# A change to a kernel

A Trainium2 kernel in raw Bass. Each change is traced through the code before it is run; then its result is given, and at the end why.

## The inputs

From the reference program:

~~~python
D_MODEL = 2048
BATCH = 1
SEQ = 256
DEPTH = 1
HEAD_DIM = 128
A_HEADS = 12
DILATED_PATTERNS = ((128, 1), (512, 4), (2048, 16))
B_HEADS = 8
M_HEADS = 4
M_HEAD_DIM = 256
MEM_LEN = 256
A_WIDTH = A_HEADS * HEAD_DIM
B_WIDTH = B_HEADS * HEAD_DIM
M_WIDTH = M_HEADS * M_HEAD_DIM
N_BRANCH = 3
BLK = 128
REL_BUCKETS = 32
REL_MAX_DIST = 2048
EPS = 1e-6
IN_WIDTHS = (A_WIDTH, A_WIDTH, A_WIDTH, A_WIDTH,
             B_WIDTH, B_WIDTH, B_WIDTH, B_WIDTH, B_HEADS,
             M_WIDTH, M_WIDTH, N_BRANCH * D_MODEL)
IN_COLS = 4 * A_WIDTH + 4 * B_WIDTH + B_HEADS + 2 * M_WIDTH + N_BRANCH * D_MODEL
kernel_name = "hybrid_gated_dilated_fox_memory_block"
_drawn_inputs = setup_inputs
def setup_inputs(seed: int = 0) -> dict:
    key = jax.random.key(seed)
    ks = jax.random.split(key, 20)
    f32 = jnp.float32
    def gain(k, shape):
        return 1.0 + 0.02 * jax.random.normal(k, shape, f32)
    return {
        "x": jax.random.normal(ks[0], (BATCH, SEQ, D_MODEL), f32),
        "mem": jax.random.normal(ks[1], (BATCH, MEM_LEN, D_MODEL), f32),
        "norm_g": gain(ks[2], (DEPTH, D_MODEL)),
        "mem_norm_g": gain(ks[3], (DEPTH, D_MODEL)),
        "w_in": jax.random.normal(ks[4], (DEPTH, D_MODEL, IN_COLS), f32) * D_MODEL ** -0.5,
        "b_forget": jnp.linspace(2.0, 6.0, B_HEADS, dtype=f32)[None]
                    + 0.1 * jax.random.normal(ks[5], (DEPTH, B_HEADS), f32),
        "b_gate": 0.02 * jax.random.normal(ks[6], (DEPTH, N_BRANCH, D_MODEL), f32),
        "rel_bias": 0.1 * jax.random.normal(ks[7], (REL_BUCKETS, A_HEADS), f32),
        "q_norm_a": gain(ks[8], (DEPTH, HEAD_DIM)),
        "k_norm_a": gain(ks[9], (DEPTH, HEAD_DIM)),
        "q_norm_b": gain(ks[10], (DEPTH, HEAD_DIM)),
        "k_norm_b": gain(ks[11], (DEPTH, HEAD_DIM)),
        "q_norm_m": gain(ks[12], (DEPTH, M_HEAD_DIM)),
        "k_norm_m": gain(ks[13], (DEPTH, M_HEAD_DIM)),
        "w_mem_kv": jax.random.normal(ks[14], (DEPTH, D_MODEL, 2 * M_WIDTH), f32) * D_MODEL ** -0.5,
        "w_proj_a": jax.random.normal(ks[15], (DEPTH, A_WIDTH, D_MODEL), f32) * A_WIDTH ** -0.5,
        "w_proj_b": jax.random.normal(ks[16], (DEPTH, B_WIDTH, D_MODEL), f32) * B_WIDTH ** -0.5,
        "w_proj_m": jax.random.normal(ks[17], (DEPTH, M_WIDTH, D_MODEL), f32) * M_WIDTH ** -0.5,
        "w_out": jax.random.normal(ks[18], (DEPTH, D_MODEL, D_MODEL), f32) * D_MODEL ** -0.5,
    }
def setup_inputs(seed=0):
    import zlib
    import numpy as np
    out = dict(_drawn_inputs(seed))
    spreads = {}
    factors = {'norm_g': 8.0,
     'mem_norm_g': 8.0,
     'b_gate': 8.0,
     'rel_bias': 8.0,
     'q_norm_a': 8.0,
     'k_norm_a': 8.0,
     'q_norm_b': 8.0,
     'k_norm_b': 8.0,
     'q_norm_m': 8.0,
     'k_norm_m': 8.0}
    for name, (base, spread) in spreads.items():
        noise = np.random.default_rng([zlib.crc32(name.encode()), seed]).standard_normal(out[name].shape)
        drawn = base * np.exp(spread * noise) if base else spread * noise
        out[name] = __import__('jax').numpy.asarray(drawn.astype(out[name].dtype))
    for name, factor in factors.items():
        out[name] = (out[name] * factor).astype(out[name].dtype)
    return out
~~~

## The kernel

This version passes the check below. Parts that the changes do not touch are left out, as marked.

~~~python
import math
import numpy as np
import concourse.bass as bass
from concourse import mybir
from concourse.alu_op_type import AluOpType as ALU
F32 = mybir.dt.float32
F32R = mybir.dt.float32r
ACT = mybir.ActivationFunctionType
AX = mybir.AxisListType
P = 128
D = 2048
S = 256
TT = S // P
KT = D // P
CW = 512
# ... lines 16 to 27 left out
UK = 2
RING = 4
CU = KT // UK
BODY_U = 4 * CU
PROJ_K = (MW // P, AW // P, BW // P)
MERGE_U = 3 * CU + sum(PROJ_K) // UK
M_GROUPS = MW // CW
A_GROUPS = AW // CW
B_GROUPS = BW // CW
AB_GROUPS = A_GROUPS + B_GROUPS
GROUPS = M_GROUPS + AB_GROUPS
LAST_M = M_GROUPS
NCH = D // CW
OZ_M, OZ_A, OZ_B = 0, PROJ_K[0], PROJ_K[0] + PROJ_K[1]
SEG = 3 * P
S_SCORES = 1
S_PV = 14
U_Z = (2, 3)
U_LOGITS = (3, 5)
U_PROBS = (4, 6)
U_OZ = (17, 18)
U_SQ = (10, 18)
U_NORM = (13, 21)
U_TURN = (15, 23)
U_SCALE = 22
U_BIAS = 28
U_CROW = (27, 28)
U_FORGET = (30, 31)
L_TURN = (11, 15)
U_PROBT = 9
U_PCOPY = 14
L_PROBT = 8
L_OZT = 13
L_MERGEDT = 10
U_OZT = 19
U_QSPLIT, U_KSPLIT, U_VSPLIT, U_PSPLIT = 24, 29, 30, 15
M_LATER = 3
U_SPLIT = (26, 27)
U_MERGEDT = 24
# ... lines 67 to 73 stand in the diff
U_MEM_SQ = (11, 12)
U_LAST_MIX, U_LAST_TURN, L_LAST_TURN, U_LAST_SPLIT = (1, 2), 3, 5, (9, 10)
OUT_RUNS = ((0, 0, 12), (1, 0, 12), (0, 12, KT), (1, 12, KT), (2, 0, KT), (3, 0, KT))
OUT_UNITS = [(n, k) for n, k0, k1 in OUT_RUNS for k in range(k0, k1, UK)]
OUT_END = [max(s for s, (m, _) in enumerate(OUT_UNITS) if m == n) + 1 for n in range(D // CW)]
U_RESULT = ((15, 15), (18, 19), (26, 27))
U_STORE = (18, 21, 29)
U_V = (27, 28)
U_GATHER = (14, 17)
U_GATHER_LATER = ((8, 11), (13, 16))
S_BLOCKS = 4
# ... lines 85 to 92 stand in the diff
                PAIR_LOADS.append(("s", 0, 2 * at))
            PAIR_UNITS.append(("s", at, q, len(PAIR_LOADS) - 1))
        else:
            k = PAIR_C + UK * sum(u[0] == "c" and u[1] == at for u in PAIR_UNITS)
            if k % LK == 0:
                PAIR_LOADS.append(("c", at, k))
            PAIR_UNITS.append(("c", at, k, PAIR_LOADS.index(("c", at, k // LK * LK))))
PAIR_LEN = len(PAIR_UNITS)
PAIR_S_END = max(i for i, u in enumerate(PAIR_UNITS) if u[0] == "s") + 1
PAIR_U = PAIR_LEN + CU + sum(PROJ_K) // UK
LOADS = MERGE_U // 2
def pair_load(s):
    return PAIR_UNITS[s][3] if s < PAIR_LEN else len(PAIR_LOADS) + (s - PAIR_LEN) // 2
PAIR_END = [max(s for s in range(PAIR_U) if pair_load(s) == i) for i in range(LOADS)]
def merge_start(m0, n):
    return m0 if fixed(n, 0) else m0 + n * PAIR_U - (PAIR_U - MERGE_U)
def last_use(slot, n):
    return max(x for x in range(n) if x % RING == slot)
def fixed(n, value):
    return isinstance(n, int) and n == value
def hybrid_block(nc, x, mem, norm_g, mem_norm_g, w_in, b_forget, b_gate, rel_bias,
                 q_norm_a, k_norm_a, q_norm_b, k_norm_b, q_norm_m, k_norm_m,
                 w_mem_kv, w_proj_a, w_proj_b, w_proj_m, w_out, consts, onehot, out):
    def sb(name, shape, dt=F32):
        return nc.alloc_sbuf_tensor(name, shape, dt)
    hT = [sb("hT_hi", [P, KT, S], F32R), sb("hT_lo", [P, KT, S], F32R)]
    mT = [sb("mT_hi", [P, KT, S], F32R), sb("mT_lo", [P, KT, S], F32R)]
    ozT = [sb("ozT_hi", [P, sum(PROJ_K), S], F32R), sb("ozT_lo", [P, sum(PROJ_K), S], F32R)]
    raw = sb("w_raw", [P, RING, LK, CW])
    whi = sb("w_hi", [P, RING, UK, CW], F32R)
    wlo = sb("w_lo", [P, RING, UK, CW], F32R)
    group = sb("group", [P, 8 * 1024])
    def part(at, n):
        return group[:, at:at + n]
    qT = part(0, 1024).rearrange("p (t b s) -> p t b s", t=TT, b=4)
    kT = part(1024, 1024).rearrange("p (i t b s) -> p t b i s", i=4, t=TT, b=4)
# ... lines 129 to 142 left out
    gx_rows = part(0, P)[0:KT]
    x_sb = part(2 * D, 2 * D).rearrange("p (t d) -> p t d", t=TT)
    split_q, split_k, split_v, split_p = ([o[:, at:at + 4].rearrange("p k s -> p (k s)") for o in ozT]
                                          for at in (12, 16, 20, 24))
# ... lines 147 to 151 left out
    mem_landed = [part(at, 1024) for at in (2048, 3072, 5120, 3072)]
# ... lines 153 to 155 left out
    gates = [part(at, 1024).rearrange("p (t c) -> p t c", t=TT) for at in (4096, 1024, 2048)]
# ... lines 157 to 170 left out
    vec_rows = sb("vec_rows", [8 + KT, P])
# ... lines 172 to 174 left out
    wf = sb("wf", [P, KT, B_HEADS])
    wf_both = ozT[0][:, 0, 0:KT * 2 * B_HEADS].rearrange("p (k h) -> p k h", k=KT)
# ... lines 177 to 181 left out
    gx = sb("gx", [P, KT])
    gm = sb("gm", [P, KT])
# ... lines 184 to 202 left out
                 for k, n in prob_blocks.items()}
    means_dram = nc.dram_tensor("mem_means", (4, TT, 32), F32, kind="Internal").ap()
    mem_dram = [nc.dram_tensor(f"turned_mem_{c}", (P, 4, 256), F32, kind="Internal").ap() for c in range(4)]
    acc = [[nc.alloc_psum_tensor(f"acc{c}{t}", [P, CW], F32) for t in range(TT)] for c in range(2)]
    side = [nc.alloc_psum_tensor(f"side{i}", [P, CW], F32) for i in range(4)]
    x_banks = side + acc[1] + side[0:2]
    p1, p3, p5, p7 = side
    p2, p4, p6, c22 = acc[0][0], acc[0][1], acc[1][0], acc[1][1]
    def x_bank(k):
        return (acc[1][0] if k == 1 else x_banks[k // 2])[:, k % 2 * S:k % 2 * S + S]
    sem = nc.alloc_semaphore
    load_in = [sem(f"load_in{i}") for i in range(RING)]
    x_in = [sem(f"x_in{i}") for i in range(len(U_X))]
    first_tile_in, first_half_in = [sem(f"first_tile_in{i}") for i in range(UK)], sem("first_half_in")
    g_in, vec_in, rel_in, mem_in = sem("g_in"), sem("vec_in"), sem("rel_in"), [sem(f"mem_in{i}") for i in range(2)]
    ident_in, cst_in = sem("ident_in"), sem("cst_in")
    bf_in, wf_in = sem("bf_in"), sem("wf_in")
    hi_done, lo_done, unit_used = sem("hi_done"), sem("lo_done"), sem("unit_used")
    tail_done = sem("tail_done")
    chunk_taken = sem("chunk_taken")
    scores_done, logits_done, probs_done = sem("scores_done"), sem("logits_done"), sem("probs_done")
    probT_copied, pv_done = sem("probT_copied"), sem("pv_done")
    mq_hi, mq_lo, mk_hi, mk_lo = sem("mq_hi"), sem("mq_lo"), sem("mk_hi"), sem("mk_lo")
    mv_hi, mv_lo, mp_hi, mp_lo = sem("mv_hi"), sem("mv_lo"), sem("mp_hi"), sem("mp_lo")
    inv_done, rden_done, oz_done = sem("inv_done"), sem("rden_done"), sem("oz_done")
    oz_turned, oz_out, oz_in = sem("oz_turned"), sem("oz_out"), sem("oz_in")
    oz_hi, oz_lo = sem("oz_hi"), sem("oz_lo")
    m_turned, m_out, m_in = sem("m_turned"), sem("m_out"), sem("m_in")
    squares, sums, means, roots = sem("squares"), sem("sums"), sem("means"), sem("roots")
    turned, turn_out = sem("turned"), sem("turn_out")
    prob_turned, prob_out, prob_in = sem("prob_turned"), sem("prob_out"), sem("prob_in")
    qT_in, kT_in, q_scaled = sem("qT_in"), sem("kT_in"), sem("q_scaled")
    z_tanh, gains_set = sem("z_tanh"), sem("gains_set")
    bias_in, bias_out, forget_out = sem("bias_in"), sem("bias_out"), sem("forget_out")
    gb_in, gate_tanh = sem("gb_in"), sem("gate_tanh")
    mixed, m_hi, m_lo = sem("mixed"), sem("m_hi"), sem("m_lo")
# ... lines 239 to 245 stand in the diff
        "summ meanm means_out means_in rootm mem_turned mem_out mem_back0 mem_back1 mem_back2 mem_back3 mT_hi mT_lo "
        "fbT fbT_sb fb vb v0 v1 vneg e u ln log1p lf ccol ccol_sb crow_sb crow_out crow_in0 crow_in1 fbias").split()}
    x_v = x.rearrange("b (t p) d -> (b p) t d", p=P)
    mem_v = mem.rearrange("b (t p) d -> (b p) t d", p=P)
    out_v = out.rearrange("b (t p) d -> (b p) t d", p=P)
    x_c = x.rearrange("b (t p) d -> (b p) t d", p=P)
    w_in_v = w_in.rearrange("l (k p) n -> (l p) k n", p=P)
    w_kv_v = w_mem_kv.rearrange("l (k p) n -> (l p) k n", p=P)
    w_pa = w_proj_a.rearrange("l (k p) n -> (l p) k n", p=P)
    w_pb = w_proj_b.rearrange("l (k p) n -> (l p) k n", p=P)
    w_pm = w_proj_m.rearrange("l (k p) n -> (l p) k n", p=P)
    w_o = w_out.rearrange("l (k p) n -> (l p) k n", p=P)
    def body_chunks(kind, b):
        if kind == "m":
            return [(w_in_v[:, :, M0:], b * CW), (w_kv_v, b * CW), (w_kv_v[:, :, MW:], b * CW),
                    (w_in_v[:, :, M0 + MW:], b * CW)]
        if kind == "a":
            return [(w_in_v[:, :, i * AW:], b * CW) for i in range(4)]
        return [(w_in_v[:, :, B0 + i * BW - A_GROUPS * CW:], b * CW) for i in range(4)]
    gate_pair = w_in_v[:, :, G0:G0 + 2 * D].rearrange("p k (g c) -> p k g c", g=2)
    def x_cols(b):
        return slice(X_COLS[b], X_COLS[b + 1])
    block = nc.Block()
    with block as block:
        @block.sync
        def _(sp):
            sp.dma_start(ident, consts[:, 0:P]).then_inc(ident_in, 16)
            sp.dma_start(gx_rows, norm_g.rearrange("l (k p) -> (l k) p", p=P)).then_inc(g_in, 16)
            def load(view, col, k, slot):
                sp.dma_start(raw[:, slot], view[:, k:k + LK, bass.ds(col, CW)]).then_inc(load_in[slot], 16)
            def mem_half(i):
                cols = slice(i * D // 2, (i + 1) * D // 2)
                sp.dma_start(mem_sb[:, :, cols], mem_v[:, :, cols]).then_inc(mem_in[i], 16)
            def sp_x(b):
                sp.dma_start(x_sb[:, :, x_cols(b)], x_v[:, :, x_cols(b)]).then_inc(x_in[b], 16)
            def loads(chunks, u0, before, beside=None):
                i = 0
                for view, col, tiles in chunks:
                    for k in range(0, tiles, LK):
                        slot = i % RING
                        if i >= RING:
                            sp.wait_ge(lo_done, u0 + 2 * (i - RING) + 2)
                        elif before is not None:
                            sp.wait_ge(lo_done, u0 + 2 * (last_use(slot, before) - before) + 2)
                        if before is None and i == 0:
                            sp.dma_start(raw[:, 0, 1], view[:, 1, bass.ds(col, CW)]).then_inc(first_tile_in[1], 16)
                            sp_x(1)
                            sp.dma_start(raw[:, 0, UK:], view[:, UK:LK, bass.ds(col, CW)]).then_inc(load_in[0], 16)
                            sp_x(2)
                        elif before is None and i == 1:
                            sp.dma_start(raw[:, 1, 0:UK], view[:, k:k + UK, bass.ds(col, CW)])\
                              .then_inc(first_half_in, 16)
                            sp.dma_start(raw[:, 1, UK:], view[:, k + UK:k + LK, bass.ds(col, CW)])\
# ... lines 299 to 301 left out
                        else:
                            load(view, col, k, slot)
                        if before is None and i == 3:
                            sp.wait_ge(pre["gx"], 1)
                            mem_half(0)
                        if before is None and i == 5:
                            mem_half(1)
                            sp.dma_start(cst[:, P:], consts[:, P:]).then_inc(cst_in, 16)
                        if beside is not None:
# ... lines 311 to 363 left out
            def body(kind, g, b, u0, before):
# ... lines 365 to 387 left out
                    if not fixed(g, 0):
                        oz_turn(g - 1, i)
                loads([(w, c, KT) for w, c in body_chunks(kind, b)], u0, before, beside)
            body("a", 0, 0, 0, None)
            for b in range(M_GROUPS):
                body("m", b + 1, b, (b + 1) * BODY_U, 2 * CU)
            ab0 = M_GROUPS * BODY_U
            for b in range(1, A_GROUPS):
                body("a", b + M_GROUPS, b, ab0 + b * BODY_U, 2 * CU)
            with sp.Fori(A_GROUPS, AB_GROUPS) as b:
                body("b", b + M_GROUPS, b, ab0 + b * BODY_U, 2 * CU)
            def merge_first(u0):
                views = [(w_in_v[:, :, G0 + i * D:], KT) for i in (2, 0, 1)]
                views += [(w_pm, PROJ_K[0]), (w_pa, PROJ_K[1]), (w_pb, PROJ_K[2])]
                def beside(i):
                    prob_turn("last", GROUPS - 1, i)
                    oz_turn(GROUPS - 1, i)
                loads([(w, 0, tiles) for w, tiles in views], u0, 2 * CU, beside)
            def merge(n, u0):
                c = (n - 1) * CW
                rest = [(w_in_v[:, :, G0 + 2 * D:], KT), (w_pm, PROJ_K[0]), (w_pa, PROJ_K[1]), (w_pb, PROJ_K[2])]
                rest = [(w, k) for w, tiles in rest for k in range(0, tiles, LK)]
                for i in range(LOADS):
                    slot = i % RING
                    if i >= RING:
                        sp.wait_ge(lo_done, u0 + PAIR_END[i - RING] + 1)
                    else:
                        sp.wait_ge(lo_done, u0 + 2 * (last_use(slot, LOADS) - LOADS) + 2)
                    if i >= len(PAIR_LOADS):
                        w, k = rest[i - len(PAIR_LOADS)]
                        load(w[:, :, CW:], c, k, slot)
                    else:
                        kind, gate, k = PAIR_LOADS[i]
                        if kind == "c":
                            load(gate_pair[:, :, gate, CW:], c, k, slot)
                        else:
# ... lines 424 to 430 stand in the diff
            with sp.Fori(1, NCH) as n:
                merge(n, merge_start(m0, n))
            def last_turn(i):
                if i == L_LAST_TURN:
                    sp.wait_ge(m_turned, NCH)
                    spread(turn_dram[2], last_squares, m_out)
                if i == L_LAST_TURN + 1:
                    sp.wait_ge(m_out, 64 * NCH)
                    gather(part(3 * 1024, 1024), turn_dram[2], m_in)
            loads([(w_o[:, k0:k1], n * CW, k1 - k0) for n, k0, k1 in OUT_RUNS], merge_start(m0, NCH), LOADS,
                  last_turn)
        @block.gpsimd
        def _(pool):
            pool.memset(half[:], -0.5).then_inc(pre["half"], 1)
            pool.wait_ge(pre["half"], 1)
            pool.memset(rel[32:33, :], 1.0).then_inc(pre["rel"], 1)
            pool.wait_ge(pre["xT"], 6)
            pool.dma_start(rel[0:32, :], rel_bias).then_inc(rel_in, 16)
            pool.dma_start(oh[:], onehot).then_inc(rel_in, 16)
            for i, (g, n) in enumerate(((q_norm_a, 1), (k_norm_a, 1), (q_norm_b, 1), (k_norm_b, 1),
                                        (q_norm_m, 2), (k_norm_m, 2))):
                row = i if n == 1 else 4 + 2 * (i - 4)
                pool.dma_start(vec_rows[row:row + n], g.rearrange("l (h p) -> (l h) p", p=P)).then_inc(vec_in, 16)
            pool.dma_start(vec_rows[8:], mem_norm_g.rearrange("l (k p) -> (l k) p", p=P)).then_inc(vec_in, 16)
            pool.dma_start(bf[:], b_forget.to_broadcast([P, B_HEADS])).then_inc(bf_in, 16)
            pool.wait_ge(pre["rel"], 1)
            pool.wait_ge(pre["meanx"], 1)
            pool.tensor_tensor(rsx[:, 0:2], msx[:, 0:2], half[:, 0:2], ALU.pow).then_inc(pre["rootx"], 1)
            for i in range(2 * M_GROUPS + 2):
                pool.wait_ge(means, i + 1)
                n = 8 if i < 2 else 4
                pool.tensor_tensor(rs[:, 0:n], ms[:, 0:n], half[:, 0:n], ALU.pow).then_inc(roots, 1)
                if i == 1:
                    pool.wait_ge(pre["meanm"], 1)
                    pool.wait_ge(pre["rootx"], 1)
                    with nc.allow_non_contiguous_dma(reason="256 words, once"):
# ... lines 467 to 478 left out
        def _(act):
            def hi(u0, s, lc, before=BODY_U):
                ld = s // 2
                slot = ld % RING
                if fixed(u0, 0) and s == 0:
                    for j in range(UK):
                        token_hi(j)
                        act.wait_ge(first_tile_in[j], 16)
                        act.activation(whi[:, 0, j], raw[:, 0, j], ACT.Copy)\
# ... lines 488 to 491 left out
                else:
                    act.wait_ge(load_in[slot], 16 * lc[slot] + 16 * (ld // RING + 1))
                if s >= RING:
                    act.wait_ge(unit_used, u0 + s - RING + 1)
                elif not fixed(u0, 0):
                    act.wait_ge(unit_used, u0 + last_use(s, before) - before + 1)
                act.activation(whi[:, s % RING], raw[:, slot, UK * (s % 2):UK * (s % 2) + UK], ACT.Copy)\
# ... lines 499 to 573 left out
            def square(kind, w, c, norm, t):
                act.wait_ge(unit_used, CU * c + CU)
# ... lines 576 to 583 left out
            def z_post(g, t):
                act.wait_ge(unit_used, BODY_U * g + BODY_U)
# ... lines 586 to 662 left out
            def body(kind, g, b, lc, attn):
                u0 = g * BODY_U
                for s in range(BODY_U):
                    if attn is None and 0 < s < CU:
# ... lines 667 to 669 left out
                    if attn is None:
# ... lines 671 to 702 left out
            per = 2 * CU // RING
# ... lines 704 to 712 left out
            merge_l = [len(range(s, LOADS, RING)) for s in range(RING)]
            def merged_split(n, t, u0=None):
                act.wait_ge(m_in, 16 * n + 16)
                if u0 is None:
                    act.wait_ge(unit_used, (LAST_M + 1) * BODY_U)
                else:
                    act.wait_ge(unit_used, u0 + PAIR_S_END)
                dst = mT[0][:, bass.ds(4 * n, 4), t * P:(t + 1) * P].rearrange("p b (i s) -> p b i s", i=4)
                act.activation(dst, oz_landed[:, t], ACT.Copy).then_inc(m_hi, 1)
            def gate_bias(n, col):
                for i, src in enumerate((2, 0, 1)):
                    act.dma_start(gate_b[:, i], b_gate[0, src:src + 1, col].to_broadcast([P, CW])).then_inc(gb_in, 16)
            def gate_tanhs(n, order, i, t):
                act.wait_ge(chunk_taken, 2 * (4 * GROUPS + 6 * n) + 2 * order + t + 1)
                act.activation(gates[i][:, t], gates[i][:, t], ACT.Tanh, scale=0.5).then_inc(gate_tanh, 1)
            def merge_first(attn):
                for s in range(MERGE_U):
                    hi(m0, s, base)
                    if s in U_Z:
                        z_post(attn[1], U_Z.index(s))
                    attention(*attn, s)
                    if s == 7:
                        act.wait_ge(logits_done, 2 * GROUPS)
                        gate_bias(0, slice(0, CW))
                    for i in range(3):
                        for t in range(TT):
                            if s == 8 * i + 11 + t:
                                gate_tanhs(0, i, i, t)
                    if s - 4 in U_TOKEN_SUMS:
                        h = U_TOKEN_SUMS.index(s - 4)
                        act.wait_ge(token_sum, 6 * h + 6)
                        act.activation(token_sums[0][:, h].rearrange("p b k s -> p (b k s)"), part(0, 1024), ACT.Copy)\
                            .then_inc(ts_hi, 1)
            def hi_pair(u0, n, s, lc):
                ld = pair_load(s)
                slot = ld % RING
                act.wait_ge(load_in[slot], 16 * lc[slot] + 16 * (ld // RING + 1))
                if s >= RING:
                    act.wait_ge(unit_used, u0 + s - RING + 1)
                else:
# ... lines 753 to 759 stand in the diff
                    if q == 2:
                        act.wait_ge(t13_done, S_BLOCKS * (n - 1) + j + 1)
                    if q == 3:
                        act.wait_ge(t4_done, S_BLOCKS * (n - 1) + j + 1)
                    first = 0 if q == 2 else 2
                else:
                    first = UK * (s % 2) if s >= PAIR_LEN else PAIR_UNITS[s][2] % LK
                act.activation(whi[:, s % RING], raw[:, slot, first:first + UK], ACT.Copy).then_inc(hi_done, 1)
            def merge(n):
                lc = [base[s] + n * merge_l[s] for s in range(RING)]
                u0 = merge_start(m0, n)
                for s in range(PAIR_U):
                    hi_pair(u0, n, s, lc)
                    if s in U_MERGED_SPLIT:
                        merged_split(n - 1, U_MERGED_SPLIT.index(s), u0)
                    if s == 7:
                        act.wait_ge(chunk_taken, 2 * (4 * GROUPS + 6 * n))
                        gate_bias(n, bass.ds(n * CW, CW))
                    if s == U_FOLD[0]:
                        act.wait_ge(unit_used, u0 + PAIR_S_END)
                        act.wait_ge(chunk_taken, 2 * (4 * GROUPS + 6 * n))
                        act.activation(fold[0], p1[:], ACT.Copy).then_inc(p1_copied, 1)
                    for t in range(TT):
                        if s == U_FOLD[2] + 1 + t:
                            gate_tanhs(n, 0, 1, t)
                        if s == U_FOLD[5 + t] + 2:
                            gate_tanhs(n, 1, 2, t)
                        if s == PAIR_LEN + CU + 3 + t:
                            gate_tanhs(n, 2, 0, t)
            merge_first(("ab", GROUPS - 1, OZ_A + 4 * (AB_GROUPS - 1)))
            with act.Fori(1, NCH) as n:
                merge(n)
            lc = [base[s] + NCH * merge_l[s] for s in range(RING)]
            u0 = merge_start(m0, NCH)
            act.wait_ge(chunk_taken, 2 * (4 * GROUPS + 6 * NCH - 1))
# ... lines 795 to 809 left out
        def _(dve):
            def lo(u0, s):
                if fixed(u0, 0) and s == 0:
                    for j in range(UK):
                        token_lo(j)
                        dve.wait_ge(*((hi_done, 1) if j else (pre["w_hi"], 1)))
                        dve.tensor_tensor(wlo[:, 0, j], raw[:, 0, j], whi[:, 0, j].bitcast(F32), ALU.subtract)\
# ... lines 817 to 819 left out
                dve.tensor_tensor(wlo[:, s % RING], raw[:, (s // 2) % RING, UK * (s % 2):UK * (s % 2) + UK],
                                  whi[:, s % RING].bitcast(F32), ALU.subtract).then_inc(lo_done, 1)
# ... lines 822 to 998 left out
            def beside_first(s):
# ... lines 1000 to 1009 left out
                if s == U_GAINS:
                    dve.wait_ge(pre["dvec"], 1)
                    dve.tensor_copy(gains[:], side[2][:, SEG:SEG + 8])
                    dve.tensor_copy(gm[:], side[2][:, SEG + 8:SEG + 8 + KT]).then_inc(pre["gm"], 1)
# ... lines 1014 to 1085 left out
            def body(kind, g, attn, b=None):
                u0 = g * BODY_U
                for s in range(BODY_U):
                    if attn is None and 0 < s < CU:
# ... lines 1090 to 1097 left out
                    if attn is None:
# ... lines 1099 to 1118 left out
                    if s in U_V:
                        t = U_V.index(s)
                        dve.wait_ge(unit_used, u0 + 3 * CU)
                        if attn is not None:
# ... lines 1123 to 1129 left out
            dve.tensor_copy(gx[:], acc[0][1][:, 0:KT]).then_inc(pre["gx"], 1)
# ... lines 1131 to 1138 left out
            def mix_last(n, t, c):
                dve.wait_ge(unit_used, merge_start(m0, n + 1))
# ... lines 1141 to 1155 left out
            def gate_in(n, i, t, bank, signal=chunk_taken):
                dve.wait_ge(gb_in, 48 * n + 48)
                dve.scalar_tensor_tensor(gates[i][:, t], bank[:], rsx[:, t:t + 1], gate_b[:, i], ALU.mult, ALU.add)\
                    .then_inc(signal, 1)
            def mix_m(n, t, done):
                dve.wait_ge(unit_used, done)
# ... lines 1162 to 1168 left out
            def mix_a(n, t, done, c):
                dve.wait_ge(unit_used, done)
# ... lines 1171 to 1197 left out
            def merge_first(attn):
                u0, c = m0, c0
                for s in range(MERGE_U):
# ... lines 1201 to 1205 left out
                    for i in range(3):
                        for t in range(TT):
                            if s == 8 * i + 10 + t:
                                dve.wait_ge(unit_used, u0 + (i + 1) * CU)
# ... lines 1210 to 1215 left out
                    if s in (30, 31):
                        mix_m(0, s - 30, u0 + 3 * CU + PROJ_K[0] // UK)
                    if s in (36, 37):
                        mix_a(0, s - 36, u0 + MERGE_U - PROJ_K[2] // UK, c)
            def lo_pair(u0, n, s):
                ld = pair_load(s)
                r = raw[:, ld % RING]
                if s < PAIR_LEN and PAIR_UNITS[s][0] == "s":
                    kind, j, q, ld = PAIR_UNITS[s]
                    if q == 0:
                        dve.wait_ge(hi_done, u0 + s + 1)
                        dve.tensor_tensor(wlo[:, s % RING, 0], r[:, 0], whi[:, s % RING, 0].bitcast(F32), ALU.subtract)\
                            .then_inc(lo_done, 1)
                        return
                    if q == 2:
                        done = S_BLOCKS * (n - 1) + j + 1
                        dve.wait_ge(lo_done, u0 + s)
                        dve.tensor_tensor(r[:, 0:2], r[:, 1::2], r[:, 0:2], ALU.subtract).then_inc(t13_done, 1)
                        dve.wait_ge(t13_done, done)
                        dve.tensor_tensor(r[:, 3], r[:, 3], r[:, 0], ALU.subtract).then_inc(t2_done, 1)
                        dve.wait_ge(t2_done, done)
                        dve.tensor_tensor(r[:, 2], r[:, 2], r[:, 3], ALU.subtract).then_inc(t4_done, 1)
                    first = 0 if q == 2 else 2
                else:
                    first = UK * (s % 2) if s >= PAIR_LEN else PAIR_UNITS[s][2] % LK
                dve.wait_ge(hi_done, u0 + s + 1)
                dve.tensor_tensor(wlo[:, s % RING], r[:, first:first + UK], whi[:, s % RING].bitcast(F32), ALU.subtract)\
                    .then_inc(lo_done, 1)
            def fold_products(u0, n, s):
                f0 = 8 * (n - 1)
                if s == U_FOLD[0]:
                    dve.wait_ge(unit_used, u0 + PAIR_S_END)
                    dve.wait_ge(p1_copied, n)
                    gate_in(n, 1, 0, p1, folded)
                    dve.tensor_tensor(fold[0], p6[:], fold[0], ALU.add).then_inc(folded, 1)
                if s == U_FOLD[1]:
                    dve.wait_ge(folded, f0 + 2)
                    dve.tensor_tensor(fold[1], p7[:], fold[0], ALU.add).then_inc(folded, 1)
                    dve.wait_ge(folded, f0 + 3)
# ... lines 1255 to 1260 stand in the diff
                                                 ALU.mult, ALU.add).then_inc(chunk_taken, 1)
                if s == U_FOLD[3]:
                    dve.tensor_tensor(fold[0], p5[:], fold[0], ALU.add).then_inc(folded, 1)
                    dve.wait_ge(folded, f0 + 5)
                    dve.scalar_tensor_tensor(gates[2][:, 0], fold[0], rsx[:, 0:1], gate_b[:, 2], ALU.mult, ALU.add)\
                        .then_inc(folded, 1)
                if s == U_FOLD[4]:
                    dve.tensor_tensor(fold[1], p5[:], fold[1], ALU.add).then_inc(folded, 1)
                    dve.wait_ge(folded, f0 + 7)
                    dve.scalar_tensor_tensor(gates[2][:, 1], fold[1], rsx[:, 1:2], gate_b[:, 2], ALU.mult, ALU.add)\
                        .then_inc(folded, 1)
                for t, bank in enumerate((p3, c22)):
                    if s == U_FOLD[5 + t]:
                        dve.wait_ge(unit_used, u0 + PAIR_LEN)
                        dve.wait_ge(folded, f0 + (8 if t else 6))
                        dve.scalar_tensor_tensor(gates[2][:, t], bank[:], rsx[:, t:t + 1], gates[2][:, t],
                                                 ALU.mult, ALU.add).then_inc(chunk_taken, 1)
            def merge(n):
                u0, c = merge_start(m0, n), c0 + 6 * n
                for s in range(PAIR_U):
                    lo_pair(u0, n, s)
                    if s in U_MIX:
                        mix_last(n - 1, U_MIX.index(s), c - 1)
                    if s == U_MERGEDT:
                        turn_merged(n - 1, oz_squares)
                    if s in U_MERGED_SPLIT:
                        merged_split(n - 1, U_MERGED_SPLIT.index(s))
                    fold_products(u0, n, s)
                    for t in range(TT):
                        if s == PAIR_LEN + CU + 2 + t:
                            dve.wait_ge(unit_used, u0 + PAIR_LEN + CU)
                            gate_in(n, 0, t, acc[0][t])
                        if s == PAIR_U - 8 + t:
                            mix_m(n, t, u0 + PAIR_LEN + CU + PROJ_K[0] // UK)
                        if s == PAIR_U - 2 + t:
                            mix_a(n, t, u0 + PAIR_U - PROJ_K[2] // UK, c)
# ... lines 1297 to 1301 left out
            def result(n, t):
                if n < NCH - 1:
                    dve.wait_ge(unit_used, u0 + OUT_END[n])
# ... lines 1305 to 1309 left out
            for s in range(NCH * CU):
# ... lines 1311 to 1317 left out
                for n, at in enumerate(U_RESULT):
                    for t in range(TT):
                        if s == at[t]:
# ... lines 1321 to 1324 left out
        def _(pe):
            def passes(s, x_pair, k, j, t, banks, first, last):
                tok = slice(t * P, (t + 1) * P)
                hi, lo = x_pair[0][:, k + j, tok], x_pair[1][:, k + j, tok]
                pe.matmul(banks[t][:], hi, whi[:, s % RING, j], start=first and j == 0, stop=False)
                pe.matmul(banks[t][:], hi, wlo[:, s % RING, j], start=False, stop=False)
                return pe.matmul(banks[t][:], lo, whi[:, s % RING, j], start=False, stop=last and j == UK - 1)
            def unit(u0, s, x_pair, k, banks, first, last):
                in_first = isinstance(u0, int) and u0 + s < CU
                if isinstance(u0, int) and u0 + s == 0:
                    for j in range(UK):
# ... lines 1336 to 1339 left out
                    o.then_inc(unit_used, 1)
                    return
                places = [(j, t) for j in range(UK) for t in range(TT)]
                toks = [slice(t * P, (t + 1) * P) for t in range(TT)]
                pe.wait_ge(hi_done, u0 + s + 1)
                for j, t in places:
                    if in_first and t == 0:
                        pe.wait_ge(pre["x_hi"], k + j + 1)
                    pe.matmul(banks[t][:], x_pair[0][:, k + j, toks[t]], whi[:, s % RING, j],
                              start=first and j == 0, stop=False)
                pe.wait_ge(lo_done, u0 + s + 1)
                for j, t in places:
                    pe.matmul(banks[t][:], x_pair[0][:, k + j, toks[t]], wlo[:, s % RING, j], start=False, stop=False)
                for j, t in places:
                    if in_first and t == 0:
                        pe.wait_ge(pre["x_lo"], k + j + 1)
                    o = pe.matmul(banks[t][:], x_pair[1][:, k + j, toks[t]], whi[:, s % RING, j], start=False,
                                  stop=last and j == UK - 1)
                o.then_inc(unit_used, 1)
# ... lines 1359 to 1386 left out
            def pv(kind, a, step):
                pe.wait_ge(probT_copied, 2 * a + step + 1)
                pe.wait_ge(chunk_taken, 8 * a + 6)
                bank = side[step]
                if kind == "m":
                    pe.wait_ge(mp_lo, a)
                    pe.wait_ge(mv_lo, a)
                    p2 = [p.rearrange("p (h t c) -> p h t c", h=2, t=TT) for p in split_p]
                    v2 = [v.rearrange("p (t c) -> p t c", t=TT) for v in split_v]
                    for t in range(TT):
                        for k in range(TT):
                            for n, (x, y) in enumerate(((0, 0), (0, 1), (1, 0))):
                                o = pe.matmul(bank[:, t * MD:(t + 1) * MD], p2[x][:, step, t, k * P:(k + 1) * P],
                                              v2[y][:, k, step * MD:(step + 1) * MD], start=k + n == 0,
                                              stop=k * n == 2)
                else:
                    for j in range(2):
                        h = 2 * step + j
                        cols = slice(h * HD, (h + 1) * HD)
                        pe.matmul(bank[:, j * S + P:(j + 1) * S], probs[:, h, 0:P], v_sb[:, 0, cols],
                                  start=True, stop=False)
                        pe.matmul(bank[:, j * S + P:(j + 1) * S], probs[:, h, P:2 * P], v_sb[:, 1, cols],
                                  start=False, stop=True)
                        o = pe.matmul(bank[:, j * S:j * S + P], probs[:, h, 2 * P:], v_sb[:, 0, cols],
# ... lines 1411 to 1435 left out
            pe.transpose(acc[0][1][:, 0:KT], gx_rows, ident[0:KT, 0:KT]).then_inc(pre["gxT"], 1)
# ... lines 1437 to 1440 left out
            def beside_first(s):
# ... lines 1442 to 1444 left out
                if s == 15:
                    pe.wait_ge(pre["x_lo"], KT)
                    pe.wait_ge(pre["wf_lo"], 1)
                    for k in range(KT):
                        pe.matmul(side[0][0:2 * B_HEADS, 0:S], wf_both[:, k], hT[0][:, k], start=k == 0, stop=False,
                                  skip_group_check=True)
                        o = pe.matmul(side[0][0:B_HEADS, 0:S], wf_hi[:, k], hT[1][:, k], start=False,
                                      stop=k == KT - 1, skip_group_check=True)
                    o.then_inc(pre["fbT"], 1)
                if s == 9:
                    pe.wait_ge(pre["x_lo"], KT)
# ... lines 1456 to 1458 left out
                    pe.transpose(side[2][:, SEG:SEG + 8 + KT], vec_rows[:], ident[0:8 + KT, 0:8 + KT])
# ... lines 1460 to 1477 left out
            def body(kind, g, attn):
                u0 = g * BODY_U
                for s in range(BODY_U):
                    w = s // CU
                    if attn is None:
# ... lines 1483 to 1485 left out
                    if s % CU == 0 and (attn is not None or w >= 2):
# ... lines 1487 to 1492 left out
                    unit(u0, s, x_pair, UK * (s % CU), acc[w % 2], s % CU == 0, s % CU == CU - 1)
            body("ab", 0, None)
            body("m", 1, ("ab", 0, OZ_A))
            body("m", 2, ("m", 1, OZ_M))
            body("ab", 3, ("m", 2, OZ_M + 4))
            with pe.Fori(2, AB_GROUPS) as b:
                body("ab", b + M_GROUPS, ("ab", b + M_GROUPS - 1, OZ_A + 4 * (b - 1)))
            m0 = GROUPS * BODY_U
            c0 = 4 * GROUPS
            def projections(u0, s, c, ready):
                for w, (k0, tiles, last) in enumerate(((OZ_M, PROJ_K[0], LAST_M + 1), (OZ_A, PROJ_K[1], M_GROUPS + A_GROUPS),
                                                       (OZ_B, PROJ_K[2], GROUPS))):
                    chunk_free(c + 3 + w)
                    for k in range(0, tiles, UK):
                        if ready and k == 0:
                            pe.wait_ge(oz_lo, 2 * last)
                        unit(u0, s, ozT, k0 + k, acc[(3 + w) % 2], k == 0, k == tiles - UK)
                        s += 1
            def merge_first(attn):
                u0, c = m0, c0
                for s in range(3 * CU):
                    if s % CU == 0:
                        chunk_free(c + s // CU)
                    attention(*attn, s)
                    unit(u0, s, hT, UK * (s % CU), acc[s // CU % 2], s % CU == 0, s % CU == CU - 1)
                projections(u0, 3 * CU, c, True)
            def block_unit(u0, s, j, q):
                slot = s % RING
                b2, b4, b3, b1 = ([x[:, j // 2, b, j % 2] for x in token_sums] for b in range(4))
                a11, a12, a22 = ([x[:, 2 * j + kk, t * P:(t + 1) * P] for x in hT] for t, kk in ((0, 0), (0, 1), (1, 1)))
                work = (((a11, p1),), ((a12, p2), (b4, p3)), ((b1, p5), (b3, p7)), ((a22, p4), (b2, p6)))[q]
                pe.wait_ge(hi_done, u0 + s + 1)
                for i, (a, bank) in enumerate(work):
                    pe.matmul(bank[:], a[0], whi[:, slot, i], start=j == 0, stop=False)
                pe.wait_ge(lo_done, u0 + s + 1)
# ... lines 1528 to 1534 stand in the diff
                banks = ((p2, p4), (p3, c22))[chunk]
                first = chunk == 1 and k == PAIR_C
                places = [(j, t) for j in range(UK) for t in range(TT)]
                toks = [slice(t * P, (t + 1) * P) for t in range(TT)]
                pe.wait_ge(hi_done, u0 + s + 1)
                for j, t in places:
                    pe.matmul(banks[t][:], hT[0][:, k + j, toks[t]], whi[:, slot, j],
                              start=first and j == 0 and t == 1, stop=False)
                pe.wait_ge(lo_done, u0 + s + 1)
                for j, t in places:
# ... lines 1545 to 1551 stand in the diff
                pe.wait_ge(ts_lo, 2)
                chunk_free(c)
                for s, (kind, at, k, ld) in enumerate(PAIR_UNITS):
                    if s == 3:
                        chunk_free(c + 1)
                    if kind == "s":
                        block_unit(u0, s, at, k)
                    else:
                        chunk_unit(u0, s, at, k)
                chunk_free(c + 2)
                for k in range(0, KT, UK):
                    unit(u0, PAIR_LEN + k // UK, hT, k, acc[0], k == 0, k == KT - UK)
                projections(u0, PAIR_LEN + CU, c, False)
            merge_first(("ab", GROUPS - 1, OZ_A + 4 * (AB_GROUPS - 1)))
            with pe.Fori(1, NCH) as n:
                merge(n)
            u0, c = merge_start(m0, NCH), c0 + 6 * NCH
            for s, (n, k) in enumerate(OUT_UNITS):
                if k == 0:
                    chunk_free(c + n)
                if (n, k) == (0, 12):
                    pe.wait_ge(m_lo, 2 * NCH)
                if s < NCH * CU - 1:
                    unit(u0, s, mT, k, acc[n % 2], k == 0, k == KT - UK)
                    continue
                pe.wait_ge(lo_done, u0 + s + 1)
                for t in range(TT):
                    for j in range(UK):
                        o = passes(s, mT, k, j, t, acc[n % 2], False, True)
                    o.then_inc(tail_done, 1)
_INS = ["x", "mem", "norm_g", "mem_norm_g", "w_in", "b_forget", "b_gate", "rel_bias", "q_norm_a", "k_norm_a",
        "q_norm_b", "k_norm_b", "q_norm_m", "k_norm_m", "w_mem_kv", "w_proj_a", "w_proj_b", "w_proj_m", "w_out"]
def shape_constants():
    p, c = np.arange(P)[:, None], np.arange(2 * P)[None, :]
    causal = np.where(c - P > p, MASKED, 0.0)
    consts = np.concatenate([np.eye(P), (c >= p) * 1.0, causal], axis=1).astype(np.float32)
# ... lines 1588 to 1617 left out
~~~

## The check

Each version is built for the chip and then run in the instruction-level simulator with its race detector on. The run must end, and the outputs must be finite and agree with the reference within bounds. A version can fail by a data race, a semaphore race, a deadlock, NaN or inf, wrong values, a read of memory that it has not written, or a refusal by the build. The simulator fills memory that was never written with NaN and refuses most reads of bytes that still belong to an earlier tile. The race detector takes semaphore waits and drains, with what follows from them, as order. Queue order serves between TensorE's matmuls and transposes, except in the row-tile case below; on another engine it does not order a compute instruction's write after an earlier compute instruction's read, whatever the distance. It also counts as data races, when nothing orders them, two engines on one PSUM bank and 32-partition quadrant, reads included; two matmuls from different row tiles of one tiling mode into one bank and quadrant; and two Pool instructions in which different Q7 cores both read or both write the same 16 partitions, the cores being counted from each operand's start partition. A wait on an engine's compute instruction covers its earlier compute instructions. Most reads of SBUF or PSUM bytes last written under another tensor's name are refused, padding included.

## Change 1, to the kernel above

~~~diff
--- before.py
+++ after.py
@@ -67,7 +67,7 @@
 U_MERGED_SPLIT = (34, 35)
 U_MIX = (3, 4)
 U_TOKEN_SUMS = (22, 28)
-U_FOLD = (21, 22, 23, 25, 26, 27, 28)
+U_FOLD = (17, 18, 23, 19, 20, 27, 28)
 U_GAINS = 12
 U_MEM_TURN = (8, 11, 14, 17)
 U_MEM_SPLIT = (20, 21, 24, 25, 26, 27, 30, 31)
@@ -85,8 +85,7 @@
 PAIR_C = 8
 PAIR_UNITS = []
 PAIR_LOADS = []
-for kind, at, run in (("s", 0, 4), ("c", 0, 2), ("s", 1, 4), ("c", 0, 2), ("s", 2, 4), ("c", 1, 1), ("s", 3, 4),
-                      ("c", 1, 3)):
+for kind, at, run in (("s", 0, 4), ("s", 1, 4), ("s", 2, 4), ("s", 3, 4), ("c", 0, 4), ("c", 1, 4)):
     for q in range(run):
         if kind == "s":
             if q == 0:
@@ -239,7 +238,7 @@
     res_in, out_sem = sem("res_in"), sem("out_sem")
     t13_done, t2_done, t4_done = sem("t13_done"), sem("t2_done"), sem("t4_done")
     p1_copied, folded, token_sum = sem("p1_copied"), sem("folded"), sem("token_sum")
-    pair_in = [sem(f"pair_in{i}") for i in range(2)]
+    pair_in = [sem(f"pair_in{i}") for i in range(RING)]
     ts_hi, ts_lo = sem("ts_hi"), sem("ts_lo")
     pre = {n: sem("pre_" + n) for n in (
         "half rel gains gxT gx gm sumx0 sumx1 sumx meanx rootx halfx xT x_hi x_lo wf_hi wf_lo dvec dvec_sb dvec_out w_hi w_lo "
@@ -424,7 +423,7 @@
                             sp.dma_start(raw[:, slot, 0::2], gate_pair[:, k:k + 2, 0, CW:][:, :, bass.ds(c, CW)])\
                                 .then_inc(load_in[slot], 16)
                             sp.dma_start(raw[:, slot, 1::2], gate_pair[:, k:k + 2, 1, CW:][:, :, bass.ds(c, CW)])\
-                                .then_inc(pair_in[slot // 2], 16)
+                                .then_inc(pair_in[slot], 16)
                     merged_turn(n - 1, i)
             m0 = GROUPS * BODY_U
             merge_first(m0)
@@ -753,7 +752,7 @@
                     act.wait_ge(unit_used, u0 + last_use(s, PAIR_U) - PAIR_U + 1)
                 if s < PAIR_LEN and PAIR_UNITS[s][0] == "s":
                     kind, j, q, ld = PAIR_UNITS[s]
-                    act.wait_ge(pair_in[slot // 2], 32 * (n - 1) + 16 * (j // 2) + 16)
+                    act.wait_ge(pair_in[slot], 16 * (n - 1) + 16)
                     if q == 0:
                         act.activation(whi[:, s % RING, 0], raw[:, slot, 0], ACT.Copy).then_inc(hi_done, 1)
                         return
@@ -1255,6 +1254,7 @@
                     dve.scalar_tensor_tensor(gates[1][:, 1], fold[1], rsx[:, 1:2], gate_b[:, 1], ALU.mult, ALU.add)\
                         .then_inc(folded, 1)
                 if s == U_FOLD[2]:
+                    dve.wait_ge(unit_used, u0 + PAIR_LEN - 4)
                     for t, bank in enumerate((p2, p4)):
                         dve.wait_ge(folded, f0 + (4 if t else 1))
                         dve.scalar_tensor_tensor(gates[1][:, t], bank[:], rsx[:, t:t + 1], gates[1][:, t],
@@ -1528,7 +1528,7 @@
                 for i, (a, bank) in enumerate(work):
                     pe.matmul(bank[:], a[0], wlo[:, slot, i], start=False, stop=False)
                 for i, (a, bank) in enumerate(work):
-                    o = pe.matmul(bank[:], a[1], whi[:, slot, i], start=False, stop=j == S_BLOCKS - 1 and bank is not p3)
+                    o = pe.matmul(bank[:], a[1], whi[:, slot, i], start=False, stop=j == S_BLOCKS - 1 and bank not in (p2, p3, p4))
                 o.then_inc(unit_used, 1)
             def chunk_unit(u0, s, chunk, k):
                 slot = s % RING
@@ -1545,7 +1545,7 @@
                     pe.matmul(banks[t][:], hT[0][:, k + j, toks[t]], wlo[:, slot, j], start=False, stop=False)
                 for j, t in places:
                     o = pe.matmul(banks[t][:], hT[1][:, k + j, toks[t]], whi[:, slot, j], start=False,
-                                  stop=j == UK - 1 and k == KT - UK and chunk == 1)
+                                  stop=j == UK - 1 and k == KT - UK)
                 o.then_inc(unit_used, 1)
             def merge(n):
                 u0, c = merge_start(m0, n), c0 + 6 * n
~~~

### Trace

1. Hunks in order.
 - `U_FOLD` becomes (17, 18, 23, 19, 20, 27, 28). This moves reads of p1, p6, p7, p5 and writes of `fold`, `gates[1]`, `gates[2]`.
 - `PAIR_UNITS` runs become s0, s1, s2, s3 (four units each), then c0 x4, c1 x4. This changes `PAIR_LOADS`, `PAIR_END`, `PAIR_S_END` and slots.
 - `pair_in` grows from 2 to 4 semaphores.
 - SP increments `pair_in[slot]`.
 - ACT waits `pair_in[slot]` for `16 * (n - 1) + 16`.
 - DVE gains `wait_ge(unit_used, u0 + PAIR_LEN - 4)` before reading p2, p4.
 - `stop` in `block_unit` excludes p2, p3, p4.
 - `stop` in `chunk_unit` no longer requires chunk 1.

2. Unit table. Units 0-3 are block 0, 4-7 block 1, 8-11 block 2, 12-15 block 3, 16-19 chunk 0 with k = 8, 10, 12, 14, and 20-23 chunk 1 with the same k. `PAIR_LEN` stays 24. `PAIR_S_END` goes from 21 to 16. With LK = 4 (as `raw[:, 0, UK:]` against `UK:LK` and two units per load imply), the loads are s0..s3 as 0-3, c0 k=8 as 4, c0 k=12 as 5, c1 k=8 as 6, c1 k=12 as 7. Then `rest` has 4+2+3+2 = 11, total 19 = `LOADS` = 38 // 2. The counts agree.

3. Raw slots. Do loads and consumers match? Loads 0-3 use slots 0-3, loads 4-7 the same again. `PAIR_END` is 3, 7, 11, 15, 17, 19, 21, 23. Load 4 waits `lo_done` u0+4, which is raised by block 0's q=3 `lo`, the last reader of slot 0; the in-place subtractions and, through `hi_done`, the ACT reads precede it. Load 7 waits u0+16 likewise. For i = 3 the wait is u0 + 2*(15-19)+2 = u0-6. In `merge_first` (38 units) load 15 is units 30, 31, so 32 = 38-6. In an earlier merge (46 units) it is units 38, 39, so 40 = 46-6. Slot 3 is free when s3 is loaded.

4. `pair_in`. Each s block has its own slot j, so one increment of 16 per merge reaches each semaphore. n=1 waits 16, n=2 waits 32, n=3 waits 48. Could two transfers on one semaphore be in flight? The next merge's DMA follows `lo_done` values beyond the units that consumed the previous one, and ACT's wait came before those. Both halves are awaited: `load_in[slot]` and `pair_in[slot]`. `load_in` counts remain ld // 4 + 1 plus `lc`. The `pre` dictionary holds 54 names and the rest is below 100, the two more semaphores included, against the 256 on the core, of which some are reserved.

5. In-place updates in `raw`, middle block j=1, units 4-7. At q=2 DVE waits `lo_done` u0+6, covering both earlier `lo` reads; those waited on ACT's copies. `t13_done` 4(n-1)+2, `t2_done` and `t4_done` the same. ACT waits t13 for q=2 and t4 for q=3. Indices depend on j only, so the reordering leaves them monotonic.

6. PE banks. p2, p4 are acc[0]; p6, c22 are acc[1]; p1, p3, p5, p7 are the sides. Chunk 0 accumulates in p2, p4 with `start` false after block 3, chunk 1 in p3 and c22, with c22 started at unit 20 (j=0, t=1). p2 and p4 now close at k=14 of chunk 0, p3 and c22 at k=14 of chunk 1, p1, p5, p6, p7 at j=3. Every group ends on its last matmul. The `not in` test compares distinct handles, identity first; an ordinary equality gives the intended answer.

7. First writes after the previous merge: the body of `chunk_free` is left out, but its call points relative to banks matter. p2 and p4 (units 1, 3) still follow `chunk_free(c)`, p6 (unit 3) still follows `chunk_free(c + 1)`. c22 is first written at unit 20, behind both. These edges are not weakened.

8. Fold step 0 at s=17. Are p1 and p6 complete? Last p1 write is unit 12, p6 unit 15; DVE and ACT both wait `unit_used` u0+16. p7 and p5 end at unit 14. PE meanwhile runs units 16-23 in p2, p4, p3, c22, which are other banks. ACT reads p1 first, and DVE's read follows `p1_copied`, so no shared bank access is unordered.

9. `folded` counts. s=17: f0+1, f0+2. s=18: waits 2, gives 3, waits 3, gives 4. s=19: fold[0] += p5 gives 5, waits 5, gives 6. s=20: gives 7, waits 7, gives 8. Step 2 at s=23 increments only `chunk_taken`, so placing it after steps 3 and 4 shifts no number. It waits f0+1 and f0+4, already met. Does s=20 overwrite `fold[1]` while gates[1][:,1] is reading it (value 4)? The wait for 5 at s=19 covers that. Does s=19 overwrite `fold[0]` under step 1's read? The wait for 3 closes it.

10. Step 2 reads p2, p4. Would u0+16 suffice? No: chunk 0 writes until unit 19. The added wait is u0+24-4 = u0+20, exactly after unit 19. PE then touches them next at unit 24, behind `chunk_free(c + 2)`. p3 and c22 are read at s=27, 28 after `unit_used` u0+24.

11. Earlier writes to `gates[1]` (s=17, formerly 21) and `gates[2]` (s=19, formerly 25) against old reads. `mix_last(n - 1)` runs at DVE s=3, 4. The q=2 waits on `lo_done` at s=6, 10 and 14 cover later DVE instructions, hence that one. ACT's `fold[0]` write waits `chunk_taken` 2*(4*GROUPS+6n), which includes mix_last. `gate_b` is awaited in `gate_in` by `gb_in` 48n+48. The addresses of `fold` and of the merged source are left out. The old schedule already wrote fold at 21, before `turn_merged` at 24, and used it at 25 and 26, after it; nothing shown runs between 17 and 21 that would own the bytes. Fold's lifetime now ends sooner, before the later gather.

12. `chunk_taken` order stays c (s=23), c+1 (27, 28), c+2. ACT tanhs sit at s=24, 25 and 29, 30, expecting +1, +2, +3, +4. They match, and each follows the DVE writes they transform.

13. `merged_split` in merges waits `unit_used` u0+16 at s=34. In the merges the token sums are read only in `block_unit`, whose last is unit 15, so 16 is the right bound.

14. Deadlock. DVE s=17 needs ACT's copy, which follows `hi` 17 and needs unit 15 from PE; unit 15 needs `lo` 15, already issued. DVE s=23 needs unit 19, whose `lo` is issued. PE unit 24 needs DVE s=23, which needs `hi` 23 and hence `unit_used` u0+20. ACT's tanh at 24 needs only DVE s=23. At the start, PE stalls before unit 3 for DVE s=4, which needs `hi` 4 and so unit 0 only. SP's stall around load 10 for DVE s=24 happens with units through 29 loaded. No cycle appears.

15. Forecast. The riskiest access is DVE's read of p2 and p4, now after chunk 0 instead of before; `dve.wait_ge(unit_used, u0 + PAIR_LEN - 4)` closes it exactly. The slot change is matched on both sides of `pair_in`. The arithmetic is the same sum, in a different order. A pass is expected, with residual risk in the unprinted aliases of `fold`.

Verdict before the run: it passes the check (chance of passing: 90 in 100).

### Result

The version passed the check. It also gave the right result on a Trainium2 chip.

## Why change 1 passed

A near version failed with a semaphore race:

~~~text
SemaphoreRace: Activation (I-2067) waits for semaphore $180 pair_in0 >= 16, which can be met by SP (I-654) (incremented it to 16) and also by SP (I-667) (incremented it to 32): on hardware the wait may pass after either.
~~~

From that version to this one:

~~~diff
--- before.py
+++ after.py
@@ -239,5 +239,5 @@
     t13_done, t2_done, t4_done = sem("t13_done"), sem("t2_done"), sem("t4_done")
     p1_copied, folded, token_sum = sem("p1_copied"), sem("folded"), sem("token_sum")
-    pair_in = [sem(f"pair_in{i}") for i in range(2)]
+    pair_in = [sem(f"pair_in{i}") for i in range(RING)]
     ts_hi, ts_lo = sem("ts_hi"), sem("ts_lo")
     pre = {n: sem("pre_" + n) for n in (
@@ -424,5 +424,5 @@
                                 .then_inc(load_in[slot], 16)
                             sp.dma_start(raw[:, slot, 1::2], gate_pair[:, k:k + 2, 1, CW:][:, :, bass.ds(c, CW)])\
-                                .then_inc(pair_in[slot // 2], 16)
+                                .then_inc(pair_in[slot], 16)
                     merged_turn(n - 1, i)
             m0 = GROUPS * BODY_U
@@ -753,5 +753,5 @@
                 if s < PAIR_LEN and PAIR_UNITS[s][0] == "s":
                     kind, j, q, ld = PAIR_UNITS[s]
-                    act.wait_ge(pair_in[slot // 2], 32 * (n - 1) + 16 * (j // 2) + 16)
+                    act.wait_ge(pair_in[slot], 16 * (n - 1) + 16)
                     if q == 0:
                         act.activation(whi[:, s % RING, 0], raw[:, slot, 0], ACT.Copy).then_inc(hi_done, 1)
~~~

Running the sixteen block units first makes the paired loads 0 to 3, in slots 0 to 3. Before the change the same loads were 0, 2, 4 and 6, in slots 0, 2, 0, 2. Under `pair_in[slot // 2]`, each semaphore then served one slot, and load 4's `sp.wait_ge(lo_done, u0 + PAIR_END[i - RING] + 1)` held the second transfer until the first had been consumed.

In the near version, slots 0 and 1 share `pair_in0`, slots 2 and 3 share `pair_in1`. SP issues loads 0 and 1 without waiting for the first to be consumed, while `16 * (j // 2) + 16` makes ACT wait for 16 at both j=0 and j=1 when n=1. The message names that wait and two SP increments, to 16 and to 32: likely the second halves of blocks 0 and 1.

`pair_in[slot]` at both ends, with `16 * (n - 1) + 16`, gives each slot one increment per merge. A slot's next paired load waits on `lo_done` beyond its previous consumer, so no two are in flight on one semaphore. That is the Trainium skill's DMA rule: one semaphore per in-flight slot.

The read of p2 and p4 stays at s=23, while chunk 0's last unit moves from 11 to 19; the read is held by `dve.wait_ge(unit_used, u0 + PAIR_LEN - 4)`, which is u0+20, after chunk 0's last unit, 19.

The trace in hindsight. The forecast was right. Step 4 decided it: each block has its own slot and semaphore, with waits of 16, 32 and 48 for n = 1, 2, 3. Step 3 supplied the reuse order, and step 10 recounted the bound u0+20 for p2 and p4. One clause of step 15 is false: it says that DVE's read of p2 and p4 came before chunk 0 in the old version. That read was at s=23 there too, behind the wait for u0+21 at s=21, and chunk 0 ended at unit 11; what changed is that chunk 0 now ends at unit 19, beyond the new `PAIR_S_END` of 16. The forecast does not depend on that clause. Steps 2 (the value of `LK`), 7 (`chunk_free`), 11 (the addresses of `fold` and the merged source, and what `mix_last` signals) and 14 (what SP stalls on around load 10) rested on left-out lines. Step 6 assumed how `not in` compares the bank handles. The passing run settles for this program that the simulator's detector finds no race in the `fold` addresses and that the simulator accepts the new `stop` flags; the chip run gave the right result.

To carry over. When a reordering of loads moves transfers to other ring slots, recompute which slots share each DMA semaphore, and check that the increment of a second transfer on it is ordered after the wait for the first, or after the first's own increment.
